# A change to a kernel

A Trainium2 kernel in raw Bass. Each change is traced through the code before it is run; then its result is given, and at the end why.

## The inputs

From the reference program:

~~~python
D_MODEL = 1024
BATCH = 1
SEQ = 512
DEPTH = 1
POOL_WIDTH = D_MODEL // 2
POOL_WINDOWS = (2, 4, 8, 16)
N_POOL_GROUPS = len(POOL_WINDOWS)
POOL_GROUP = POOL_WIDTH // N_POOL_GROUPS
HEAD_DIM = 64
N_HEADS = (D_MODEL // 2) // HEAD_DIM
N_KV = 2
HEADS_PER_KV = N_HEADS // N_KV
Q_WIDTH = N_HEADS * HEAD_DIM
KV_WIDTH = N_KV * HEAD_DIM
CMP_STRIDE = 16
CMP_BLOCK = 2 * CMP_STRIDE
CMP_HIDDEN = 4 * HEAD_DIM
SLC_BLOCK = 64
N_SELECT = 16
WINDOW = 512
Q_BLOCK = SLC_BLOCK
ALIBI_MAX = 8.0
MIX_SIZES = (POOL_WIDTH, Q_WIDTH, KV_WIDTH, KV_WIDTH, KV_WIDTH, KV_WIDTH, KV_WIDTH, KV_WIDTH, 3 * N_HEADS, 2 * D_MODEL)
MIX_IN = sum(MIX_SIZES)
V_SLOTS = (3, 5, 7)
D_FF = 2816
ALPHA = (2.0 * DEPTH) ** 0.25
BETA = (8.0 * DEPTH) ** -0.25
LN_EPS = 1e-5
NEG = -1e30
FORCE = 1e9
kernel_name = 'hybrid_pool_nsa_macaron_block'
~~~

The reference program's inputs, by name, type and shape:

~~~text
x: float32 [1, 512, 1024]
c: float32 [1, 1024]
ln_in_g: float32 [1024]
ln_in_b: float32 [1024]
w_ada: float32 [1, 1024, 9216]
b_ada: float32 [1, 9216]
ffn1_w_in: float32 [1, 1024, 5632]
ffn1_w_out: float32 [1, 2816, 1024]
ln1_g: float32 [1, 1024]
ln1_b: float32 [1, 1024]
w_mix_in: float32 [1, 1024, 3864]
pool_w: float32 [1, 4, 128, 128]
pool_scale: float32 [1, 512]
cmp_pos_k: float32 [1, 32, 64]
cmp_k_w1: float32 [1, 2048, 256]
cmp_k_w2: float32 [1, 256, 64]
cmp_pos_v: float32 [1, 32, 64]
cmp_v_w1: float32 [1, 2048, 256]
cmp_v_w2: float32 [1, 256, 64]
w_branch_a: float32 [1, 512, 1024]
w_branch_b: float32 [1, 512, 1024]
w_mix_out: float32 [1, 1024, 1024]
ln2_g: float32 [1, 1024]
ln2_b: float32 [1, 1024]
ffn2_w_in: float32 [1, 1024, 5632]
ffn2_w_out: float32 [1, 2816, 1024]
ln3_g: float32 [1, 1024]
ln3_b: float32 [1, 1024]
~~~

## The kernel

This version passes the check below. Parts that the changes do not touch are left out, as marked.

~~~python
import math
from contextlib import ExitStack
import numpy as np
import concourse.bass as bass
from concourse import mybir
F32 = mybir.dt.float32
F32R = mybir.dt.float32r
ALU = mybir.AluOpType
ACT = mybir.ActivationFunctionType
AX = mybir.AxisListType
P = 128
D = 1024
T = 512
KT = D // P
TT = T // P
F = 2816
FT = F // P
HEADS, HEAD = 8, 64
GROUPS = 2
HPG = HEADS // GROUPS
STRIDE = 16
N_CMP = T // STRIDE - 1
# ... lines 23 to 27 left out
NEG = -1e30
EPS = 1e-5
ALPHA = 2.0 ** 0.25
# ... lines 31 to 44 left out
C_BADA, C_LNG, C_LNB, C_PSCALE, C_C = 0, 72, 104, 136, 140
N_COLS = 148
LNS = 4
P_OFF = [0, 128, 384, 768]
P_LEN = 1280
# ... lines 50 to 56 stand in the diff
O_HHI = O_X + 4 * KT * T
O_HLO = O_HHI + 4 * KT * T
O_RAW = O_HLO + 4 * KT * T
# ... lines 60 to 62 left out
O_ACC = O_ADARAW + 3 * 2048
O_SCR = O_ACC + 3 * 4096
O_REGION = O_SCR + 4 * 2048
O_CONST = O_REGION + 2 * FT * 4 * T
# ... lines 67 to 73 stand in the diff
            return nc.alloc_sbuf_tensor_at(name, shape, dt, offset=offset)
        ctx.enter_context(nc.sbuf_tensor("whole", [P, 53200], F32))
        X = at("X", [P, KT, T], O_X)
        h_hi = at("h_hi", [P, KT, T], O_HHI, F32R)
        h_lo = at("h_lo", [P, KT, T], O_HLO, F32R)
# ... lines 79 to 81 left out
        ada_raw = at("ada_raw", [P, 3, 512], O_ADARAW)
        acc = at("acc", [P, 3, 1024], O_ACC)
        scr = at("scr", [P, 4, T], O_SCR)
# ... lines 85 to 91 stand in the diff
        V = at("V", [P, 2, TT, P], R + 12288)
        vT = at("vT", [P, 2, T], R + 16384)
        w1v = at("w1v", [P, PAIRS, 256], R)
# ... lines 95 to 119 left out
        ident = at("ident", [P, P], o)
        ones = at("ones", [P, P], o + 512)
        VC = at("VC", [P, P], o + 1024)
        colv = at("colv", [P, N_COLS], o + 1536)
        ada = at("ada", [P, 72], o + 2144)
        mod = at("mod", [P, 6, 8], o + 2432)
        cact = at("cact", [P, 8], o + 2624)
# ... lines 127 to 131 left out
        colp = at("colp", [P, 24], o + 4480)
        assert o + 4576 <= 229344
        psum = ctx.enter_context(nc.psum_tensor("psum", [P, 8, T], F32))
        def bank(n, w=T):
            return psum[:, n, 0:w]
        def sem(name):
            return ctx.enter_context(nc.semaphore(name))
        raw_landed = [sem(f"raw_landed{i}") for i in range(2)]
        ada_landed = [sem(f"ada_landed{i}") for i in range(3)]
        ada0_landed = [sem(f"ada0_landed{i}") for i in range(KT)]
# ... lines 142 to 147 left out
        split_done = sem("split_done")
        panels_used = sem("panels_used")
# ... lines 150 to 152 left out
        ada_acc_start = sem("ada_acc_start")
        ada_cols = sem("ada_cols")
        ada_taken = sem("ada_taken")
# ... lines 156 to 158 left out
        q_added = sem("q_added")
        sq_done = sem("sq_done")
        stats_ready = sem("stats_ready")
# ... lines 162 to 168 stand in the diff
        std_done = sem("std_done")
        mod_ready = sem("mod_ready")
        scaled = sem("scaled")
        xhat_done = sem("xhat_done")
        h_made = sem("h_made")
        h_hi_done = sem("h_hi_done")
        h_split = sem("h_split")
        x_scaled = sem("x_scaled")
        z_done = sem("z_done")
        tanh_done = sem("tanh_done")
        gated = sem("gated")
        hidden_made = sem("hidden_made")
        act_hi_done = sem("act_hi_done")
        act_split = sem("act_split")
        kv_blocks = sem("kv_blocks")
        act_evac = sem("act_evac")
# ... lines 185 to 225 left out
        N_ADA = {1: 6, "mix": 6, 2: 2}
# ... lines 227 to 236 left out
        def _(sp):
            def panel(p, src, width=1024, slot=None):
                need(sp, split_done, p - 1)
                sp.dma_start(raw[:, slot, 0:width], src).then_inc(raw_landed[slot], 16)
            def ada_unit(phase, step, q):
                u = ADA_BASE[phase] + N_ADA[phase] * step + q
                need(sp, ada_used, u - (2 if N_ADA[phase] == 6 else 1))
                col = (ADA_CHUNK[phase] + q // 2) * 1024 + (q % 2) * 512
                sp.dma_start(ada_raw[:, q % 3, :], ada_w[step, :, col:col + 512]).then_inc(
# ... lines 246 to 264 stand in the diff
                    step(it, False)
                ob = base + IN_PANELS
                with sp.Fori(0, 2) as it:
                    for m4 in range(4):
                        off = 0
                        for j, kn in enumerate(OUT_SPLIT):
                            i = 3 * m4 + j
                            panel(ob + 12 * it + i,
                                  ffn_out[n - 1, 4 * it + m4, :, off * P:(off + kn) * P],
                                  width=kn * P, slot=i % 2)
                            off += kn
# ... lines 276 to 285 stand in the diff
                p = B_MIX + i
                if name == "poolw":
                    panel(p, pool_w[:, :], width=512, slot=p % 2)
                else:
                    panel(p, mix_w[k8, :, :], slot=p % 2)
# ... lines 291 to 298 left out
            for i in range(3 * KT):
                branch_panel(i + 2)
                for q in range(2 * (i % 3), 2 * (i % 3) + 2):
                    ada_unit("mix", i // 3, q)
            for m in range(KT):
# ... lines 304 to 311 stand in the diff
        def _(gp):
            gp.memset(ones[:, :], 1.0).then_inc(memset_done, 1)
            def split(p, slot):
                gp.wait_ge(split_hi, p + 1)
                gp.tensor_tensor(w_lo[:, slot, :], raw[:, slot % 2, :], w_hi[:, slot, :].bitcast(F32),
                                 ALU.subtract).then_inc(split_done, 1)
            def splits(start, end):
# ... lines 319 to 321 left out
                with gp.Fori(head, tail) as it:
                    for slot in range(4):
                        split(4 * it + slot, slot)
                for p in range(4 * tail, end):
# ... lines 326 to 342 stand in the diff
                ws = slice(kk * P, (kk + 1) * P)
                pe.matmul(o_, w_hi[:, wslot, ws], xh, start=first, stop=False)
                pe.matmul(o_, w_hi[:, wslot, ws], xl, start=False, stop=False)
                return pe.matmul(o_, w_lo[:, wslot, ws], xh, start=False, stop=last)
            def panel_over_h(p, wslot, b, h_wait=None):
                pe.wait_ge(split_done, p + 1)
                for k in range(KT):
                    if h_wait is not None:
# ... lines 351 to 364 stand in the diff
                    for t in range(TT):
                        ins = pe.transpose(psum[:, 6 + i, t * P:(t + 1) * P],
                                           scr[:, i, t * P:(t + 1) * P], ident[:, :])
                    ins.then_inc(stats_ready, 1)
                for i in range(2):
                    pe.wait_ge(rows_made, 2 * L + i + 1)
# ... lines 371 to 403 stand in the diff
                                k += 1
                            ins.then_inc(panels_used, 1)
                out_tiles(0)
                out_tiles(1)
                pe.wait_ge(ada_taken, ada0 + N_ADA[n] // 2)
                norm_stats(1 if n == 1 else 3)
# ... lines 410 to 426 stand in the diff
                n = MIX8.index(name)
                b = n % 2
                if n in (2, 3):
                    pe.wait_ge(kv_blocks, 4 * (n - 1))
                if n > 3:
                    pe.wait_ge(act_evac, n - 3)
                p = pidx[name]
                panel_over_h(p, p % 4, b, h_wait)
# ... lines 435 to 464 left out
            pe.wait_ge(act_evac, MIX8.index("gate") - 1)
# ... lines 466 to 471 left out
            pe.wait_ge(act_evac, MIX8.index("q3") - 1)
# ... lines 473 to 561 left out
            for m in range(KT):
# ... lines 563 to 574 left out
                pe.wait_ge(split_done, p + 1)
# ... lines 576 to 579 left out
                for k in range(4):
                    ins = product(bank(b + 3), p % 4, 4 + k, o_hi[:, k, :], o_lo[:, k, :], k == 0, k == 3)
                ins.then_inc(panels_used, 1)
            pe.wait_ge(br_mixed, KT)
            pe.wait_ge(ada_used, ADA_BASE["mix"] + 8 * N_ADA["mix"])
# ... lines 585 to 591 stand in the diff
                for k in range(KT):
                    if m == 0:
                        pe.wait_ge(br_split, k + 1)
# ... lines 595 to 601 stand in the diff
        def _(act):
            chain = [0]
            def link(ins):
                chain[0] += 1
                ins.then_inc(act_chain, 1)
                act.wait_ge(act_chain, chain[0])
            def split(p, slot, filled):
                act.wait_ge(raw_landed[slot % 2], 16 * filled)
                need(act, panels_used, p - 3)
                act.activation(w_hi[:, slot, :], raw[:, slot % 2, :], ACT.Copy).then_inc(split_hi, 1)
            todo = [0]
            def split_before(used):
                while todo[0] < min(used + 3, N_PANELS):
                    p = todo[0]
                    split(p, p % 4, p // 2 + 1)
                    todo[0] += 1
            def wait_used(used):
                split_before(used)
                act.wait_ge(panels_used, used)
            def square(L, m):
# ... lines 622 to 624 left out
                else:
                    act.wait_ge(z_done, 8 * (L - 1) + m + 1)
                if m >= 2:
                    act.wait_ge(q_added, 7 * L + max(m - 2, 1))
                act.activation(scr[:, 2 + m % 2, :], X[:, m, :], ACT.Square).then_inc(sq_done, 1)
# ... lines 630 to 671 stand in the diff
                act.wait_ge(hidden_made, cb + FT)
                act.activation(act_hi[:, FT - 1, :], scr[:, (FT - 1) % 2, :], ACT.Copy).then_inc(act_hi_done, 1)
            act.dma_start(colv[:, :], cols[:, :]).then_inc(cols_landed, 16)
            act.dma_start(ident[:, :], ident_in[:, :]).then_inc(const_landed, 16)
# ... lines 676 to 679 left out
            act.activation(cact[:, :], colv[:, C_C:C_C + 8], ACT.Tanh, scale=0.5).then_inc(c_tanh, 1)
# ... lines 681 to 689 left out
            act.wait_ge(panels_used, B_MIX)
# ... lines 691 to 696 left out
            def taken(name):
                return B_MIX + MIX.index(name) + 1
            def k8_bank(name):
                return MIX8.index(name) % 2
            for g in range(4):
                wait_used(taken(f"u{g}"))
# ... lines 703 to 706 left out
                act.activation(pads[:, g % 2, 16:528], bank(k8_bank(f"u{g}")), ACT.Copy).then_inc(act_evac, 1)
                if g >= 1:
                    act.wait_ge(pool_delta, g + 1)
                    act.activation(pool_hi[:, g - 1, :], pads[:, 2 + (g - 1) % 2, 16:528],
# ... lines 711 to 724 stand in the diff
                wait_used(taken(f"q{j}"))
                act.activation(qT[:, j, :], bank(k8_bank(f"q{j}")), ACT.Copy, scale=HEAD ** -0.5).then_inc(act_evac, 1)
            act.wait_ge(cmp_shifted, 1)
            act.activation(Pc[:, :, :, 0:N_CMP], Pc[:, :, :, 0:N_CMP], ACT.Exp).then_inc(cmp_exp, 1)
            for br, name in enumerate(("kslc", "kwin")):
                wait_used(taken(name))
                act.activation(kT[:, br, :], bank(k8_bank(name)), ACT.Copy).then_inc(act_evac, 1)
            for g in range(4):
                act.wait_ge(pool_mixed, g + 1) if g < 3 else wait_used(taken("poolw"))
                act.activation(pool_hi[:, g, :], bank(4 + g % 2), ACT.Copy,
                               scale=colv[:, C_PSCALE + g:C_PSCALE + g + 1]).then_inc(poolout_hi, 1)
            for v, name in enumerate(("vslc", "vwin")):
                wait_used(taken(name))
                act.activation(vT[:, v, :], bank(k8_bank(name)), ACT.Copy).then_inc(act_evac, 1)
# ... lines 739 to 745 left out
            def take_turned(u):
                if u >= 2:
                    act.wait_ge(o_made, u - 1)
                for gi in (0, 2):
# ... lines 750 to 752 left out
                    act.activation(PT[:, u % 2, off:off + w], bank(PT_BANK[gi], w), ACT.Copy).then_inc(turned_act, 1)
            def take_head(h):
                j, g = h % HPG, h // HPG
                act.wait_ge(o_made, 2 * h + 2)
                act.activation(o_hi[64 * g:64 * g + 64, j, :], psum[64 * g:64 * g + 64, 6 + h % 2, :],
                               ACT.Copy).then_inc(o_hi_done, 1)
# ... lines 759 to 766 left out
            for m in range(KT):
                b = 4 * (m % 2)
                for q in range(2):
# ... lines 770 to 772 left out
                    act.activation(tab[:, m % 2, q, :], bank(b + q), ACT.Tanh, scale=0.5).then_inc(br_tanh, 1)
                act.wait_ge(br_mixed, m + 1)
                act.activation(mixed_hi[:, m, :], tab[:, m % 2, 0, :], ACT.Copy).then_inc(br_hi, 1)
# ... lines 776 to 787 left out
        def _(dve):
            chain = [0]
            def link(ins):
                chain[0] += 1
                ins.then_inc(dve_chain, 1)
                dve.wait_ge(dve_chain, chain[0])
# ... lines 794 to 806 left out
            def squares(L, m):
# ... lines 808 to 813 left out
                dve.tensor_tensor(scr[:, 1, :], a, scr[:, 2 + m % 2, :], ALU.add).then_inc(q_added, 1)
            def modulation(b, chunk):
# ... lines 816 to 819 left out
                dve.tensor_tensor(ada[:, 8 * chunk:8 * chunk + 8], colp[:, 0:8],
                                  colv[:, C_BADA + 8 * chunk:C_BADA + 8 * chunk + 8],
                                  ALU.add).then_inc(ada_taken, 1)
            def norm_columns(L):
                g = colv[:, C_LNG + 8 * L:C_LNG + 8 * L + 8]
                b = colv[:, C_LNB + 8 * L:C_LNB + 8 * L + 8]
                if L < 3:
                    sh = ada[:, 24 * L:24 * L + 8]
                    sc = ada[:, 24 * L + 8:24 * L + 16]
                    link(dve.tensor_scalar(mod[:, 5, :], sc, 1.0, None, ALU.add))
                    dve.tensor_tensor(mod[:, 0, :], mod[:, 5, :], g, ALU.mult)
                    link(dve.tensor_tensor(mod[:, 1, :], mod[:, 5, :], b, ALU.mult))
                    dve.tensor_scalar(mod[:, 2, :], g, ALPHA, None, ALU.mult)
                    dve.tensor_scalar(mod[:, 3, :], b, ALPHA, None, ALU.mult)
                    dve.tensor_tensor(mod[:, 1, :], mod[:, 1, :], sh, ALU.add).then_inc(mod_ready, 1)
                else:
                    dve.tensor_scalar(mod[:, 2, :], g, 1.0, None, ALU.mult)
                    dve.tensor_scalar(mod[:, 3, :], b, 1.0, None, ALU.mult).then_inc(mod_ready, 1)
            def norm(L):
# ... lines 839 to 848 left out
                dve.tensor_scalar(st[:, 3, :], st[:, 3, :], 0.0, EPS, ALU.max, ALU.add).then_inc(var_done, 1)
# ... lines 850 to 856 left out
                for i, row in enumerate((5, 7)):
                    if i:
                        dve.wait_ge(stats_small, L + 1)
                    dve.tensor_tensor(scr[:, i, :].rearrange("p (t c) -> p t c", c=P),
                                      ident[:, :].rearrange("p (o c) -> p o c", o=1).broadcast_to([P, TT, P]),
# ... lines 862 to 876 stand in the diff
                dve.wait_ge(ada_landed[q % 3], 16 * ada_slot_count(phase, step, q))
                a = acc[:, q // 2, (q % 2) * 512:(q % 2) * 512 + 512]
                if isinstance(step, int):
                    sc = cact[:, step:step + 1]
                else:
                    sc = cact[:, bass.ds(step, 1)]
                if isinstance(step, int) and step == 0:
                    dve.tensor_scalar(a, ada_raw[:, q % 3, :], sc, None, ALU.mult).then_inc(ada_used, 1)
                else:
                    dve.wait_ge(ada_used, u - N_ADA[phase] + 1)
                    dve.scalar_tensor_tensor(a, ada_raw[:, q % 3, :], sc, a, ALU.mult, ALU.add).then_inc(ada_used, 1)
            def feed_forward(n):
                base, cb = in_base(n), chunk_base(n)
                def lo(c, b):
                    dve.wait_ge(act_hi_done, cb + c + 1)
                    if isinstance(c, int):
                        hi, lo_ = act_hi[:, c, :], act_lo[:, c, :]
                    else:
# ... lines 895 to 917 stand in the diff
                    chunk(it, 0, False)
                    chunk(it, 1, False)
# ... lines 920 to 926 stand in the diff
                        modulation(6, gate_chunk + m)
                    if m == 0:
                        dve.wait_ge(ada_taken, cols0 + 1)
                        link(dve.tensor_scalar(mod[:, 4, :], ada[:, 8 * gate_chunk:8 * gate_chunk + 8], factor,
                                               None, ALU.mult))
                    if m == 3:
                        dve.wait_ge(ada_taken, cols0 + chunks)
                        dve.wait_ge(x_scaled, 8 * L)
                        norm_columns(L)
                    dve.wait_ge(panels_used, used(m))
                    dve.wait_ge(x_scaled, 8 * (L - 1) + m + 1)
                    dve.scalar_tensor_tensor(X[:, m, :], bank(4 + m % 2), mod[:, 4, m:m + 1], X[:, m, :],
                                             ALU.mult, ALU.add).then_inc(z_done, 1)
                    if m >= 1:
                        squares(L, m - 1)
                    sums(L, m)
                squares(L, KT - 1)
# ... lines 944 to 975 stand in the diff
            norm(1)
            norm_tiles(1)
            def taken(name):
                return B_MIX + MIX.index(name) + 1
            dve.wait_ge(h_split, 16)
# ... lines 981 to 984 left out
            for kv, name in enumerate(("kc", "vc")):
                dve.wait_ge(panels_used, taken(name))
# ... lines 987 to 996 left out
            for g, w in enumerate(WINDOWS):
                dve.wait_ge(act_evac, g + 1)
# ... lines 999 to 1003 left out
                step = 2
# ... lines 1005 to 1014 left out
                dve.tensor_tensor(s[:, 16:32], head, u[:, 16:32], ALU.subtract).then_inc(pool_delta, 1)
                if g >= 1:
                    dve.wait_ge(pool_hi_done, g)
                    dve.tensor_tensor(pool_lo[:, g - 1, :], pads[:, 2 + (g - 1) % 2, 16:528],
                                      pool_hi[:, g - 1, :].bitcast(F32), ALU.subtract).then_inc(pool_split, 1)
            dve.wait_ge(pool_hi_done, 4)
            dve.tensor_tensor(pool_lo[:, 3, :], pads[:, 3, 16:528],
                              pool_hi[:, 3, :].bitcast(F32), ALU.subtract).then_inc(pool_split, 1)
# ... lines 1023 to 1029 left out
            dve.scalar_tensor_tensor(scr[0:CROWS, 0, :], sq, 1.0, hb, ALU.add, ALU.mult).then_inc(cmp_act, 1)
# ... lines 1031 to 1134 left out
            for m in range(KT):
# ... lines 1136 to 1139 left out
                for q in range(2):
                    dve.wait_ge(br_tanh, 2 * m + q + 1)
                    dve.scalar_tensor_tensor(tab[:, m % 2, q, :], tab[:, m % 2, q, :], 1.0, bank(b + 2 + q),
                                             ALU.add, ALU.mult).then_inc(br_gated, 1)
                dve.wait_ge(br_gated, 2 * m + 2)
                dve.tensor_tensor(tab[:, m % 2, 0, :], tab[:, m % 2, 0, :], tab[:, m % 2, 1, :],
                                  ALU.add).then_inc(br_mixed, 1)
# ... lines 1147 to 1155 left out
def _tiles(w):
    K, N = w.shape
    return np.ascontiguousarray(w.reshape(K // P, P, N // P, P).transpose(2, 1, 0, 3)).reshape(N // P, P, K)
def _constants():
# ... lines 1160 to 1163 left out
    end = np.arange(N_CMP) * STRIDE + 2 * STRIDE - 1
    d = t[:, None] - end[None, :]
    slopes = 2.0 ** -np.arange(1.0, HEADS + 1)
    cb = np.where(d[:, None, :] < 0, NEG, -slopes[None, :, None] * d[:, None, :]).astype(np.float32)
    cb = cb.reshape(TT, P, HEADS, N_CMP).transpose(1, 0, 2, 3)
# ... lines 1169 to 1174 left out
def _mixer_columns():
    q0, kv0, g0 = 512, 1024, 1792
    br0 = g0 + 24
    at = {f"u{g}": np.arange(P) + P * g for g in range(4)}
# ... lines 1179 to 1181 left out
        at[n] = np.arange(P) + kv0 + P * i
# ... lines 1183 to 1187 left out
def kernel(**inputs):
# ... lines 1189 to 1193 left out
    arrays = {}
    arrays["xT"] = np.ascontiguousarray(a["x"][0].T.reshape(KT, P, T).transpose(1, 0, 2))
    arrays["cols"] = np.ascontiguousarray(np.concatenate(
        [column(a["b_ada"][0])] + [column(v) for v in (a["ln_in_g"], a["ln1_g"][0], a["ln2_g"][0], a["ln3_g"][0],
# ... lines 1198 to 1205 stand in the diff
    padded = np.concatenate([a["w_mix_in"][0], np.zeros((D, 1), np.float32)], axis=1)
    arrays["mix_w"] = _tiles(padded[:, cols])
    arrays["pool_w"] = np.ascontiguousarray(a["pool_w"][0].transpose(1, 0, 2)).reshape(P, 4 * P)
    heads = np.concatenate([np.concatenate([np.arange(64) + 64 * j, np.arange(64) + 64 * (4 + j)]) for j in range(4)])
    arrays["branch_w"] = np.concatenate([_tiles(a["w_branch_a"][0]), _tiles(a["w_branch_b"][0][heads])], axis=2)
    arrays["mixout_w"] = _tiles(a["w_mix_out"][0])
    arrays["w1"] = np.stack([a[n][0].reshape(PAIRS, P, 256).transpose(1, 0, 2) for n in ("cmp_k_w1", "cmp_v_w1")])
    arrays["w2"] = np.ascontiguousarray(
        np.stack([a[n][0].reshape(HID_T, P, HEAD) for n in ("cmp_k_w2", "cmp_v_w2")]).transpose(2, 0, 1, 3))
    arrays["pos"] = np.ascontiguousarray(
        np.stack([a[n][0].reshape(PAIRS, P).T for n in ("cmp_pos_k", "cmp_pos_v")], axis=1))
    arrays.update(_constants())
    nc = _bacc.Bacc("TRN2", target_bir_lowering=False, num_devices=1)
    ins = {}
    for name in arrays:
# ... lines 1221 to 1227 stand in the diff
    return np.ascontiguousarray(got.reshape(D, T).T).reshape(1, T, D)
~~~

## The check

Each version is built for the chip and then run in the instruction-level simulator with its race detector on. The run must end, and the outputs must be finite and agree with the reference within bounds. A version can fail by a data race, a semaphore race, a deadlock, NaN or inf, wrong values, a read of memory that it has not written, or a refusal by the build. The simulator fills memory that was never written with NaN and refuses most reads of bytes that still belong to an earlier tile.

## Change 1, to the kernel above

~~~diff
--- before.py
+++ after.py
@@ -50,7 +50,10 @@
 PT_OFF = [0, 512, 896, 1152]
 PT_GROUPS = [[0], [1], [2, 3]]
 PT_BANK = [4, 5, 0]
-ADA_DIRECT = 3
+FIRST = 6
+FIRST_PANELS = [[0, 1], [], [2], [], [3], [4], [5], [6]]
+POOL_NORM = 5
+LAST_ORDER = [0, 1, 5, 2, 3, 6, 4, 7]
 UNITS = [(h, br) for h in range(HEADS) for br in range(2)]
 SBUF_BASE = 16512
 O_X = SBUF_BASE
@@ -67,7 +70,7 @@
 def need(eng, sem, value):
     if not isinstance(value, int) or value > 0:
         eng.wait_ge(sem, value)
-def build(nc, xT, cols, ada_w, ffn_in, ffn_out, mix_w, pool_w, branch_w, mixout_w,
+def build(nc, xT, cols, ada_w, ada1, ffn_in, ffn_out, mix_w, pool_w, branch_w, mixout_w,
           w1, w2, pos, ident_in, dist_in, cbias_in, cmask_in, icnt_in, out):
     with ExitStack() as ctx:
         def at(name, shape, offset, dt=F32):
@@ -85,7 +88,8 @@
         hbuf = at("hbuf", [P, KT, T], O_REGION + 20480)
         act_hi = at("act_hi", [P, FT, T], O_REGION, F32R)
         act_lo = at("act_lo", [P, FT, T], O_REGION + FT * 2048, F32R)
-        ada_start = at("ada_start", [P, KT, 2048], O_REGION)
+        ada_first = [at(f"ada_first{k}", [P, KT, 2 * P], O_REGION + (8192 * k if k < 2 else 20480 + 8192 * k))
+                     for k in range(KT)]
         R = O_REGION
         qT = at("qT", [P, 4, T], R)
         kT = at("kT", [P, 2, T], R + 8192)
@@ -162,7 +166,14 @@
         stats_small = sem("stats_small")
         rows_made = sem("rows_made")
         rows_ready = sem("rows_ready")
-        ada_direct = sem("ada_direct")
+        rows_copied = sem("rows_copied")
+        first_step = sem("first_step")
+        first_acc = sem("first_acc")
+        first_cols = sem("first_cols")
+        first_summed = sem("first_summed")
+        first_mod = sem("first_mod")
+        xhat_pool = sem("xhat_pool")
+        pool_scaled = sem("pool_scaled")
         cmp_turned = sem("cmp_turned")
         cmp_hidden_T = sem("cmp_hidden_T")
         var_done = sem("var_done")
@@ -246,19 +257,20 @@
                     ada_landed[q % 3], 16)
             def feed_forward(n):
                 base = in_base(n)
-                def step(it, with_ada, with_panels=True):
+                def step(it, with_ada, started=0):
                     for j in range(4):
                         c = 2 * it + 2 + j // 2
-                        if with_panels:
+                        if j >= started:
                             panel(base + 4 * it + 4 + j, ffn_in[n - 1, c, j % 2, :, :], slot=j % 2)
                         if with_ada:
                             per = N_ADA[n]
                             for q in ([0, 1], [2], [3, 4], [5])[j]:
                                 if q < per:
                                     ada_unit(n, it, q)
-                for j in range(2 if n == 1 else 0, 4):
-                    panel(base + j, ffn_in[n - 1, j // 2, j % 2, :, :], slot=j % 2)
-                step(0, True)
+                if n == 2:
+                    for j in range(4):
+                        panel(base + j, ffn_in[n - 1, j // 2, j % 2, :, :], slot=j % 2)
+                step(0, True, 3 if n == 1 else 0)
                 with sp.Fori(1, KT) as it:
                     step(it, True)
                 with sp.Fori(KT, FT // 2 - 1) as it:
@@ -276,10 +288,10 @@
             for i in range(4):
                 sp.dma_start(X[:, 2 * i:2 * i + 2, :], xT[:, 2 * i:2 * i + 2, :]).then_inc(
                     x_landed[i], 16)
-            for j in range(2):
-                panel(j, ffn_in[0, 0, j, :, :], slot=j)
             for k in range(KT):
-                sp.dma_start(ada_start[:, k, :], ada_w[k, :, 0:2048]).then_inc(ada0_landed[k], 16)
+                for p in FIRST_PANELS[k]:
+                    panel(p, ffn_in[0, p // 2, p % 2, :, :], slot=p % 2)
+                sp.dma_start(ada_first[k][:, :, :], ada1[k, :, :, :]).then_inc(ada0_landed[k], 16)
             feed_forward(1)
             k8 = 0
             for i, name in enumerate(MIX):
@@ -304,8 +316,8 @@
                 p = B_MIXOUT + m
                 panel(p, mixout_w[m, :, :], slot=p % 2)
             feed_forward(2)
-            for m in range(KT):
-                sp.wait_ge(x_scaled, 8 * 3 + m + 1)
+            for i, m in enumerate(LAST_ORDER):
+                sp.wait_ge(x_scaled, 8 * 3 + i + 1)
                 sp.dma_start(out[m, :, :], X[:, m, :]).then_inc(out_stored, 16)
             sp.wait_ge(out_stored, 16 * KT)
         @block.gpsimd
@@ -326,17 +338,24 @@
                     split(p, p % 4)
             start = 0
             for L, end in enumerate((B_FFN1, B_MIX, B_FFN2)):
-                if end:
+                if L:
                     splits(start, end + 3)
-                else:
-                    for p in range(3):
-                        split(p, p)
-                start = end + 3
+                start = end + 3 if L else FIRST + 1
                 for m in range(KT):
+                    if L == 0:
+                        for p in FIRST_PANELS[m]:
+                            split(p, p % 4)
                     gp.wait_ge(h_hi_done, 8 * L + m + 1)
                     gp.tensor_tensor(h_lo[:, m, :], hbuf[:, m, :], h_hi[:, m, :].bitcast(F32),
                                      ALU.subtract).then_inc(h_split, 1)
             splits(start, N_PANELS)
+            gp.wait_ge(z_done, 8 * 3)
+            for m in range(POOL_NORM, KT):
+                gp.wait_ge(rows_copied, 2 * 1 + 1)
+                gp.tensor_tensor(X[:, m, :], X[:, m, :], scr[:, 2, :], ALU.mult).then_inc(pool_scaled, 1)
+                gp.wait_ge(rows_copied, 2 * 1 + 2)
+                gp.wait_ge(pool_scaled, m - POOL_NORM + 1)
+                gp.tensor_tensor(X[:, m, :], X[:, m, :], scr[:, 3, :], ALU.subtract).then_inc(xhat_pool, 1)
         @block.tensor
         def _(pe):
             def product(o_, wslot, kk, xh, xl, first, last):
@@ -351,14 +370,22 @@
                         pe.wait_ge(h_split, h_wait + k + 1)
                     ins = product(bank(b), wslot, k, h_hi[:, k, :], h_lo[:, k, :], k == 0, k == KT - 1)
                 ins.then_inc(panels_used, 1)
-            def turn_modulation(s, b, count, taken=None):
-                if taken is not None:
-                    pe.wait_ge(ada_taken, taken)
+            def turn_modulation(s, b, taken):
+                need(pe, ada_taken, taken)
                 for m in range(8):
                     ins = pe.transpose(psum[:, b + m // 4, (m % 4) * P:(m % 4) * P + P],
                                        acc[:, s, m * P:(m + 1) * P], ident[:, :])
-                if count:
-                    ins.then_inc(ada_cols, 1)
+                ins.then_inc(ada_cols, 1)
+            def turn_first(k):
+                pe.wait_ge(first_acc, 2 * (k + 1))
+                if k == 0:
+                    pe.wait_ge(rows_copied, 2)
+                if k >= 2:
+                    pe.wait_ge(first_summed, k - 1)
+                for q in range(4):
+                    ins = pe.transpose(psum[:, 6 + k % 2, q * P:(q + 1) * P],
+                                       acc[:, k % 2, q * P:(q + 1) * P], ident[:, :])
+                ins.then_inc(first_cols, 1)
             def norm_stats(L):
                 for i, added in enumerate((s_added, q_added)):
                     pe.wait_ge(added, 7 * (L + 1))
@@ -371,33 +398,46 @@
                     pe.matmul(bank(6 + i), ones[:, :], scr[:, i, :], start=True, stop=True).then_inc(rows_ready, 1)
             def feed_forward(n):
                 base, cb = in_base(n), chunk_base(n)
-                def chunk(it, c2, first=False):
+                def chunk(it, c2, b):
                     c = 2 * it + c2
-                    need(pe, hidden_made, cb + c - 1)
+                    need(pe, hidden_made, cb + c - 1 if b == 2 * c2 else 0)
                     for gu in range(2):
-                        panel_over_h(base + 2 * c + gu, 2 * c2 + gu, 2 * c2 + gu,
-                                     (0 if n == 1 else 16) if first and gu == 0 else None)
-                chunk(0, 0, True)
-                chunk(0, 1)
-                with pe.Fori(1, FT // 2) as it:
-                    chunk(it, 0)
-                    chunk(it, 1)
+                        panel_over_h(base + 2 * c + gu, 2 * c2 + gu, b + gu)
+                h0 = 0 if n == 1 else 16
+                if n == 1:
+                    turn_first(0)
+                for i in range(FIRST * KT):
+                    k, m = divmod(i, FIRST)
+                    if m == 0:
+                        if n == 1 and k + 1 < KT:
+                            turn_first(k + 1)
+                        pe.wait_ge(h_split, h0 + k + 1)
+                    if i % 8 == 0:
+                        pe.wait_ge(split_done, base + i // 8 + 1)
+                    ins = product(bank(m), (i // 8) % 4, i % 8, h_hi[:, k, :], h_lo[:, k, :], k == 0, k == KT - 1)
+                    if i % 8 == 7:
+                        ins.then_inc(panels_used, 1)
+                chunk(1, 1, 6)
+                with pe.Fori(2, FT // 2) as it:
+                    chunk(it, 0, 0)
+                    chunk(it, 1, 2)
                 ob = base + IN_PANELS
                 pe.wait_ge(ada_used, ADA_BASE[n] + 8 * N_ADA[n])
-                pe.wait_ge(act_split, cb + FT)
                 zb = 0 if n == 1 else 16
-                ada0 = 1 if n == 1 else 7
+                ada0 = 0 if n == 1 else 6
                 def out_tiles(it):
                     for m4 in range(4):
                         m = 4 * it + m4
                         if it == 0 and m4 < N_ADA[n] // 2:
-                            turn_modulation(m4, 6, True, ada0 + m4)
+                            turn_modulation(m4, 6, ada0 + m4)
                         if not isinstance(it, int) or m >= 2:
                             pe.wait_ge(z_done, zb + m - 1)
                         k = 0
                         for j, kn in enumerate(OUT_SPLIT):
                             i = 3 * m4 + j
                             pe.wait_ge(split_done, ob + 12 * it + i + 1)
+                            if it == 0 and m4 == 0:
+                                pe.wait_ge(act_split, cb + k + kn)
                             for kk in range(kn):
                                 ins = product(bank(4 + m4 % 2), i % 4, kk, act_hi[:, k, :],
                                               act_lo[:, k, :], k == 0, k == FT - 1)
@@ -410,17 +450,6 @@
             pe.wait_ge(memset_done, 1)
             pe.wait_ge(const_landed, 16 * 4)
             norm_stats(0)
-            for k in range(ADA_DIRECT):
-                pe.wait_ge(ada0_landed[k], 16)
-            pe.wait_ge(ada_acc_start, 1)
-            for c in range(16):
-                for k in range(ADA_DIRECT):
-                    ins = pe.matmul(psum[:, 5, c:c + 1], ada_start[:, k, c * P:(c + 1) * P], cact[:, k:k + 1],
-                                    start=(k == 0), stop=(k == ADA_DIRECT - 1))
-            ins.then_inc(ada_direct, 1)
-            pe.wait_ge(ada_acc_start, KT - ADA_DIRECT + 1)
-            turn_modulation(0, 0, False)
-            turn_modulation(1, 2, True)
             feed_forward(1)
             pidx = {name: B_MIX + i for i, name in enumerate(MIX)}
             def k8_panel(name, h_wait=None):
@@ -585,7 +614,7 @@
             for m in range(KT):
                 p = B_MIXOUT + m
                 if m < 3:
-                    turn_modulation(m, 6, True, 4 + m)
+                    turn_modulation(m, 6, 3 + m)
                 if m >= 2:
                     pe.wait_ge(z_done, 8 + m - 1)
                 pe.wait_ge(split_done, p + 1)
@@ -595,7 +624,7 @@
                     ins = product(bank(4 + m % 2), p % 4, k, mixed_hi[:, k, :], mixed_lo[:, k, :],
                                   k == 0, k == KT - 1)
                 ins.then_inc(panels_used, 1)
-            pe.wait_ge(ada_taken, 7)
+            pe.wait_ge(ada_taken, 6)
             norm_stats(2)
             feed_forward(2)
         @block.scalar
@@ -630,42 +659,66 @@
             def norm(L):
                 act.wait_ge(var_done, L + 1)
                 act.activation(st[:, 4, :], st[:, 3, :], ACT.Sqrt).then_inc(std_done, 1)
-                if L == 0:
-                    split_before(0)
-                act.wait_ge(mod_ready, L + 1)
+                if L in (0, 3):
+                    for i in range(2):
+                        act.wait_ge(rows_ready, 2 * L + i + 1)
+                        act.activation(scr[:, 2 + i, :], bank(6 + i), ACT.Copy).then_inc(rows_copied, 1)
+                if L:
+                    act.wait_ge(mod_ready, L + 1)
                 if L < 3:
                     def make_h(m):
                         act.wait_ge(xhat_done, 8 * L + m + 1)
+                        if L == 0:
+                            act.wait_ge(first_mod, m + 1)
                         act.activation(hbuf[:, m, :], X[:, m, :], ACT.Identity,
                                        bias=mod[:, 1, m:m + 1], scale=mod[:, 0, m:m + 1]).then_inc(h_made, 1)
-                    make_h(0)
+                    if L:
+                        make_h(0)
                     for m in range(KT):
-                        if m + 1 < KT:
+                        if L == 0:
+                            for p in FIRST_PANELS[m]:
+                                split(p, p % 4, p // 2 + 1)
+                                todo[0] += 1
+                            make_h(m)
+                        elif m + 1 < KT:
                             make_h(m + 1)
                         act.wait_ge(h_made, 8 * L + m + 1)
                         act.activation(h_hi[:, m, :], hbuf[:, m, :], ACT.Copy).then_inc(h_hi_done, 1)
-                for m in range(KT):
-                    act.wait_ge(xhat_done, 8 * L + m + 1)
+                if L == 0:
+                    act.wait_ge(mod_ready, 1)
+                for m in range(KT) if L < 3 else LAST_ORDER:
+                    if L == 3 and m >= POOL_NORM:
+                        act.wait_ge(xhat_pool, m - POOL_NORM + 1)
+                    else:
+                        act.wait_ge(xhat_done, 8 * L + m + 1)
                     act.activation(X[:, m, :], X[:, m, :], ACT.Identity,
                                    bias=mod[:, 3, m:m + 1], scale=mod[:, 2, m:m + 1]).then_inc(x_scaled, 1)
             def feed_forward(n):
                 base, cb = in_base(n), chunk_base(n)
-                def chunk(it, c2):
+                def chunk(it, c2, b=None):
                     c = 2 * it + c2
                     if not (isinstance(c, int) and c == 0):
                         act.wait_ge(hidden_made, cb + c)
                         act.activation(act_hi[:, c - 1, :] if isinstance(c, int) else
                                        act_hi[:, bass.ds(c - 1, 1), :].rearrange("p o t -> p (o t)"),
                                        scr[:, 1 - c2, :], ACT.Copy).then_inc(act_hi_done, 1)
-                    split(base + 2 * c + 3, (2 * c2 + 3) % 4, base // 2 + c + 2)
-                    act.wait_ge(panels_used, base + 2 * c + 1)
+                    if b is None:
+                        split(base + 2 * c + 3, (2 * c2 + 3) % 4, base // 2 + c + 2)
+                        act.wait_ge(panels_used, base + 2 * c + 1)
                     need(act, act_split, cb + c - 1)
-                    act.activation(scr[:, c2, :], bank(2 * c2), ACT.Tanh, scale=0.5).then_inc(tanh_done, 1)
-                    split(base + 2 * c + 4, 2 * c2, base // 2 + c + 3)
-                assert todo[0] == base + 3
-                chunk(0, 0)
-                chunk(0, 1)
-                with act.Fori(1, FT // 2) as it:
+                    act.activation(scr[:, c2, :], bank(2 * c2 if b is None else b), ACT.Tanh,
+                                   scale=0.5).then_inc(tanh_done, 1)
+                    if b is None:
+                        split(base + 2 * c + 4, 2 * c2, base // 2 + c + 3)
+                wait_used(base + FIRST)
+                for c in range(FIRST // 2):
+                    chunk(c // 2, c % 2, 2 * c)
+                p = base + 9
+                split(p, p % 4, p // 2 + 1)
+                act.wait_ge(panels_used, base + 7)
+                chunk(1, 1, 6)
+                split(p + 1, (p + 1) % 4, (p + 1) // 2 + 1)
+                with act.Fori(2, FT // 2) as it:
                     chunk(it, 0)
                     chunk(it, 1)
                 todo[0] = base + IN_PANELS + 3
@@ -711,14 +764,14 @@
                                    ACT.Copy).then_inc(pool_hi_done, 1)
             act.wait_ge(pool_delta, 5)
             act.activation(pool_hi[:, 3, :], pads[:, 3, 16:528], ACT.Copy).then_inc(pool_hi_done, 1)
-            wait_used(taken("gate"))
-            act.activation(vT[:, 0, :], bank(k8_bank("gate")), ACT.Tanh, scale=0.5).then_inc(act_evac, 1)
             act.wait_ge(cmp_hidden, 1)
             hb = psum[0:CROWS, 2, :]
             sq = scr[0:CROWS, 1, :]
             act.activation(sq, hb, ACT.Square).then_inc(cmp_sq, 1)
             act.wait_ge(cmp_arg, 1)
             act.activation(sq, sq, ACT.Tanh, scale=GELU_A).then_inc(cmp_tanh, 1)
+            wait_used(taken("gate"))
+            act.activation(vT[:, 0, :], bank(k8_bank("gate")), ACT.Tanh, scale=0.5).then_inc(act_evac, 1)
             wait_used(taken("q0"))
             act.activation(qT[:, 0, :], bank(k8_bank("q0")), ACT.Copy, scale=HEAD ** -0.5).then_inc(act_evac, 1)
             for j in range(1, 4):
@@ -862,15 +915,23 @@
                                       st[:, row, :].rearrange("p (t o) -> p t o", o=1).broadcast_to([P, TT, P]),
                                       ALU.mult).then_inc(rows_made, 1)
             def normalize_tile(L, m):
-                if m < KT:
-                    dve.wait_ge(rows_ready, 2 * L + 1)
-                    dve.tensor_tensor(X[:, m, :], X[:, m, :], bank(6), ALU.mult).then_inc(scaled, 1)
+                if m < (POOL_NORM if L == 3 else KT):
+                    if L:
+                        dve.wait_ge(rows_ready, 2 * L + 1)
+                    else:
+                        dve.wait_ge(rows_copied, 1)
+                    dve.tensor_tensor(X[:, m, :], X[:, m, :], bank(6) if L else scr[:, 2, :],
+                                      ALU.mult).then_inc(scaled, 1)
                 if m >= 1:
-                    dve.wait_ge(rows_ready, 2 * L + 2)
+                    if L:
+                        dve.wait_ge(rows_ready, 2 * L + 2)
+                    else:
+                        dve.wait_ge(rows_copied, 2)
                     dve.wait_ge(scaled, 8 * L + m)
-                    dve.tensor_tensor(X[:, m - 1, :], X[:, m - 1, :], bank(7), ALU.subtract).then_inc(xhat_done, 1)
+                    dve.tensor_tensor(X[:, m - 1, :], X[:, m - 1, :], bank(7) if L else scr[:, 3, :],
+                                      ALU.subtract).then_inc(xhat_done, 1)
             def norm_tiles(L):
-                for m in range(KT + 1):
+                for m in range((POOL_NORM if L == 3 else KT) + 1):
                     normalize_tile(L, m)
             def ada_unit(phase, step, q):
                 u = ADA_BASE[phase] + N_ADA[phase] * step + q
@@ -895,23 +956,24 @@
                         hi = act_hi[:, bass.ds(c, 1), :].rearrange("p o t -> p (o t)")
                         lo_ = act_lo[:, bass.ds(c, 1), :].rearrange("p o t -> p (o t)")
                     dve.tensor_tensor(lo_, scr[:, b, :], hi.bitcast(F32), ALU.subtract).then_inc(act_split, 1)
-                def chunk(it, c2, with_ada):
+                def chunk(it, c2, with_ada, b=None):
                     c = 2 * it + c2
                     if not (isinstance(c, int) and c == 0):
                         lo(c - 1, 1 - c2)
                     dve.wait_ge(tanh_done, cb + c + 1)
-                    dve.scalar_tensor_tensor(scr[:, c2, :], scr[:, c2, :], 1.0, bank(2 * c2),
+                    b0 = 2 * c2 if b is None else b
+                    dve.scalar_tensor_tensor(scr[:, c2, :], scr[:, c2, :], 1.0, bank(b0),
                                              ALU.add, ALU.mult).then_inc(gated, 1)
                     if with_ada:
                         per = N_ADA[n] // 2
                         for q in range(per * c2, per * c2 + per):
                             ada_unit(n, it, q)
                     dve.wait_ge(gated, cb + c + 1)
-                    dve.wait_ge(panels_used, base + 2 * c + 2)
-                    dve.tensor_tensor(scr[:, c2, :], scr[:, c2, :], bank(2 * c2 + 1), ALU.mult).then_inc(hidden_made, 1)
-                chunk(0, 0, True)
-                chunk(0, 1, True)
-                with dve.Fori(1, KT) as it:
+                    dve.wait_ge(panels_used, base + (FIRST if b is not None and b < FIRST else 2 * c + 2))
+                    dve.tensor_tensor(scr[:, c2, :], scr[:, c2, :], bank(b0 + 1), ALU.mult).then_inc(hidden_made, 1)
+                for c in range(4):
+                    chunk(c // 2, c % 2, True, 2 * c)
+                with dve.Fori(2, KT) as it:
                     chunk(it, 0, True)
                     chunk(it, 1, True)
                 with dve.Fori(KT, FT // 2) as it:
@@ -920,7 +982,7 @@
                 lo(FT - 1, (FT - 1) % 2)
             def residual(L, gate_chunk, factor, used):
                 chunks = 1 if L == 3 else 3
-                cols0 = {1: 1, 2: 4, 3: 7}[L]
+                cols0 = {1: 0, 2: 3, 3: 6}[L]
                 for m in range(KT):
                     if m < chunks:
                         dve.wait_ge(ada_cols, cols0 + m + 1)
@@ -944,32 +1006,44 @@
             dve.wait_ge(c_tanh, 1)
             link(dve.scalar_tensor_tensor(cact[:, :], cact[:, :], 1.0, colv[:, C_C:C_C + 8], ALU.add, ALU.mult))
             dve.tensor_scalar(cact[:, :], cact[:, :], 0.5, None, ALU.mult).then_inc(ada_acc_start, 1)
-            a01 = acc[:, 0:2, :].rearrange("p s c -> p (s c)")
             for m in range(KT):
                 sums(0, m)
                 if m >= 1:
                     squares(0, m)
+            g0, b0 = colv[:, C_LNG:C_LNG + 8], colv[:, C_LNB:C_LNB + 8]
+            dve.tensor_scalar(mod[:, 2, :], g0, ALPHA, None, ALU.mult)
+            dve.tensor_scalar(mod[:, 3, :], b0, ALPHA, None, ALU.mult).then_inc(mod_ready, 1)
+            def first_sums(k):
+                dve.wait_ge(ada0_landed[k], 16)
+                if k >= 2:
+                    dve.wait_ge(first_cols, k - 1)
+                for r in range(KT):
+                    a = acc[:, k % 2, (r % 2) * 2 * P:(r % 2) * 2 * P + 2 * P]
+                    w = ada_first[k][:, r, :]
+                    if r < 2:
+                        ins = dve.tensor_scalar(a, w, cact[:, r:r + 1], None, ALU.mult)
+                    else:
+                        dve.wait_ge(first_step, (KT - 2) * k + r - 1)
+                        ins = dve.scalar_tensor_tensor(a, w, cact[:, r:r + 1], a, ALU.mult, ALU.add)
+                    ins.then_inc(first_step if r < KT - 2 else first_acc, 1)
+            def first_columns(k):
+                dve.wait_ge(first_cols, k + 1)
+                link(dve.tensor_reduce(colp[:, 0:2], bank(6 + k % 2).rearrange("p (a s c) -> p s a c", a=2, s=2),
+                                       AX.XY, ALU.add))
+                link(dve.tensor_tensor(ada[:, k:16:8], colp[:, 0:2], colv[:, C_BADA + k:C_BADA + 16:8], ALU.add))
+                link(dve.tensor_scalar(mod[:, 5, k:k + 1], ada[:, 8 + k:9 + k], 1.0, None, ALU.add))
+                dve.tensor_tensor(mod[:, 0, k:k + 1], mod[:, 5, k:k + 1], g0[:, k:k + 1], ALU.mult)
+                dve.scalar_tensor_tensor(mod[:, 1, k:k + 1], b0[:, k:k + 1], mod[:, 5, k:k + 1], ada[:, k:k + 1],
+                                         ALU.mult, ALU.add).then_inc(first_mod, 1)
+            first_sums(0)
             norm(0)
+            first_sums(1)
+            normalize_tile(0, 0)
             for k in range(KT):
-                normalize_tile(0, k)
-                if k >= ADA_DIRECT:
-                    dve.wait_ge(ada0_landed[k], 16)
-                    dve.wait_ge(ada_acc_start, k - ADA_DIRECT + 1)
-                    if k == ADA_DIRECT:
-                        ins = dve.tensor_scalar(a01, ada_start[:, k, :], cact[:, k:k + 1], None, ALU.mult)
-                    else:
-                        ins = dve.scalar_tensor_tensor(a01, ada_start[:, k, :], cact[:, k:k + 1], a01,
-                                                       ALU.mult, ALU.add)
-                    ins.then_inc(ada_acc_start, 1)
-            normalize_tile(0, KT)
-            dve.wait_ge(ada_direct, 1)
-            link(dve.tensor_tensor(ada[:, 0:16], psum[:, 5, 0:16], colv[:, C_BADA:C_BADA + 16], ALU.add))
-            dve.wait_ge(ada_cols, 1)
-            link(dve.tensor_reduce(colp[:, 0:16], psum[:, 0:4, :].rearrange("p b (m c) -> p (b m) c", c=P),
-                                   AX.X, ALU.add))
-            dve.tensor_tensor(ada[:, 0:16], ada[:, 0:16], colp[:, 0:16], ALU.add).then_inc(ada_taken, 1)
-            dve.wait_ge(ada_taken, 1)
-            norm_columns(0)
+                normalize_tile(0, k + 1)
+                if k + 2 < KT:
+                    first_sums(k + 2)
+                first_columns(k)
             feed_forward(1)
             ob1 = B_FFN1 + IN_PANELS
             residual(1, 2, 0.25, lambda m: ob1 + 3 * m + 3)
@@ -1198,8 +1272,11 @@
                                                       a["ln_in_b"], a["ln1_b"][0], a["ln2_b"][0], a["ln3_b"][0])]
         + [column(a["pool_scale"][0]), column(a["c"][0])], axis=1))
     arrays["ada_w"] = np.ascontiguousarray(a["w_ada"][0]).reshape(KT, P, 9 * D)
+    arrays["ada1"] = a["w_ada"][0][:, :2 * D].reshape(KT, P, 2, KT, P).transpose(3, 1, 0, 2, 4).reshape(KT, P, KT, 2 * P)
     def ffn_in(w):
-        return np.stack([_tiles(w[:, :F]), _tiles(w[:, F:])], axis=1)
+        panels = np.stack([_tiles(w[:, :F]), _tiles(w[:, F:])], axis=1).reshape(2 * FT, P, KT, P)
+        first = panels[:FIRST].transpose(2, 0, 1, 3).reshape(FIRST, KT, P, P).transpose(0, 2, 1, 3)
+        return np.concatenate([first, panels[FIRST:]]).reshape(FT, 2, P, D)
     arrays["ffn_in"] = np.stack([ffn_in(a["ffn1_w_in"][0]), ffn_in(a["ffn2_w_in"][0])])
     arrays["ffn_out"] = np.stack([_tiles(a["ffn1_w_out"][0]), _tiles(a["ffn2_w_out"][0])])
     cols = _mixer_columns()
@@ -1221,7 +1298,7 @@
         arrays[name] = np.ascontiguousarray(arrays[name])
         ins[name] = nc.dram_tensor(f"in_{name}", arrays[name].shape, F32, kind="ExternalInput").ap()
     out = nc.dram_tensor("out_0", (KT, P, T), F32, kind="ExternalOutput").ap()
-    build(nc, *[ins[n] for n in ("xT", "cols", "ada_w", "ffn_in", "ffn_out", "mix_w", "pool_w", "branch_w",
+    build(nc, *[ins[n] for n in ("xT", "cols", "ada_w", "ada1", "ffn_in", "ffn_out", "mix_w", "pool_w", "branch_w",
                                  "mixout_w", "w1", "w2", "pos", "ident", "dist", "cbias", "cmask", "icnt")], out)
     r = _run(nc, [{f"in_{n}": v for n, v in arrays.items()}], core_ids=[0])
     got = r.results[0]["out_0"]
~~~

### Trace

1. The diff in order.
- Constants: `ADA_DIRECT` goes; `FIRST = 6`, `FIRST_PANELS`, `POOL_NORM = 5`, `LAST_ORDER` arrive.
- `build` takes `ada1`; the `ada_first[k]` buffers replace `ada_start` in the region.
- Semaphores: `rows_copied`, `first_step`, `first_acc`, `first_cols`, `first_summed`, `first_mod`, `xhat_pool`, `pool_scaled` are new; `ada_direct` goes.
- SP: panels 0 to 6 are interleaved with eight `ada_first` loads; the last store follows `LAST_ORDER`.
- GpSimd: splits of the first panels inside L = 0; normalization of tiles 5 to 7 at L = 3.
- PE: `turn_first(k)` into banks 6 and 7; the first six FFN tiles run k-major in banks 0 to 5; chunk 3 uses banks 6 and 7; `ada_taken` targets drop by one.
- ACT: row copies to `scr[:, 2:4]`, new `make_h` order, the first four chunks by bank, the gate moved later.
- DVE: `first_sums`, `first_columns`, normalization from `scr` at L = 0.
- Host: `ada1` and the reordered `ffn_in`.

2. Region layout. `ada_first[0]` holds region bytes 0 to 8192, `ada_first[1]` 8192 to 16384, and k = 2 starts at 20480 + 16384 = 36864. `hbuf` lies at 20480 to 36864. k = 7 ends at 20480 + 57344 + 8192 = 86016, below 2·22·2048 = 90112. No overlap.

3. Row copies. ACT writes `scr[:, 2 + i, :]` after `act.wait_ge(rows_ready, 2 * L + i + 1)`. At L = 0 the earlier users of those slots are the squares, consumed under `q_added`. PE reaches `rows_ready` only after waiting for the sums (`pe.wait_ge(added, 7 * (L + 1))`), so the copies come after the square readers. DVE then reads them behind `rows_copied` 1 and 2. This closes.

4. Does `first_sums` keep its chains? r = 0..5 increment `first_step` (6 per k), and r = 6, 7 increment `first_acc` (2 per k). For k = 0, r = 2 waits for 1 and r = 7 waits for 6, which is the completion of r = 5, its own half's predecessor. For k = 1, r = 2 waits for 7. For k = 2 the buffer `acc[:, 0]` is rewritten after `first_cols` reaches 1, so the transposes of k = 0 have finished. Correct.

5. Does dropping every wait on `ada_acc_start` expose `cact`? Its last writer and its new readers are all on DVE. The Trainium skill warns that a same-engine read-after-write needs a wait; `sums` and `squares` stand between, partly in left-out lines. The printed lines do not settle whether a wait on one of their completions is there. Possible only, and left open.

6. `turn_first`. Its waits are:
`pe.wait_ge(first_acc, 2 * (k + 1))`, `rows_copied` 2 when k = 0, and for k >= 2 `pe.wait_ge(first_summed, k - 1)`.
k = 0: `first_acc` reaches 2 after `first_sums(0)`; ACT has copied both rows out of banks 6 and 7; the transposes write bank 6 and `first_cols` becomes 1. k = 1: `first_acc` 4 after `first_sums(1)`; bank 7 is written; `first_cols` becomes 2. k = 2: the wait is for `first_summed >= 1`.

7. Who increments `first_summed`? The natural place is the reader of banks 6 and 7, in `first_columns`:
`link(dve.tensor_reduce(colp[:, 0:2], bank(6 + k % 2)..., AX.XY, ALU.add))`.
`link` does `ins.then_inc(dve_chain, 1)`, which is another semaphore. The next two instructions are also under `link`. The `mod[:, 0, k:k + 1]` product increments nothing, and the last instruction ends in `.then_inc(first_mod, 1)`. `first_sums` increments only `first_step` or `first_acc`.

8. Could another line do it? The name `first_summed` is introduced by this diff, so a left-out line, being untouched, cannot use it. Among the printed lines it occurs twice: its creation and the PE wait. No increment exists, so its value stays 0.

9. When does PE meet it? In `feed_forward(1)`, `turn_first(0)` runs first. At i = 0 (k = 0, m = 0) `turn_first(1)` runs, then PE waits for `h_split` 1 and `split_done` 1, and issues i = 0..5 into banks 0 to 5. At i = 6 (k = 1, m = 0) `turn_first(2)` is called and PE stops at `first_summed >= 1`. Only six products are issued; panel 0 needs eight, so `panels_used` is still 0.

10. Can the other engines free it?
- DVE: loop k = 0 does `first_sums(2)` (its `first_cols` 1 is met) and `first_columns(0)`. k = 1 does `first_sums(3)` (`first_cols` 2 is met) and `first_columns(1)`. k = 2 calls `first_sums(4)`, which waits for `first_cols` 3, and that needs `turn_first(2)`. DVE stops.
- ACT: tiles m = 0 and 1 get their `first_mod`; at m = 2 panel 2 is split and `make_h(2)` waits for `first_mod` 3. It stops.
- GpSimd: after h tiles 0 and 1, it waits for `h_hi_done` 3.
- SP: its panels wait on `split_done`, so it stops as well.
All engines are then waiting and nothing in flight increments `first_summed`.

11. Does anything fail before that? The order up to the stall:
- bank 6 is overwritten after `rows_copied` 2, and DVE reads bank 6 after `first_cols` 1 while PE writes bank 7, a different bank;
- products use banks 0 to 5;
- w slots 0 to 2 are filled once, with no reuse;
- `mod[:, 0]` and `mod[:, 1]` columns are read by ACT after `first_mod`, whose increment sits on the later DVE instruction of an in-order queue.
Nothing on that stretch is unordered in the printed lines.

12. Operand legality of the new pieces. The `tensor_reduce` input is one bank viewed as two columns by two by 128, reduced over a and c into `colp[:, 0:2]`. `ada[:, k:16:8]` picks 2 columns, and `colv[:, C_BADA + k:C_BADA + 16:8]` picks 2. One PSUM input per DVE instruction. The GpSimd products touch only SBUF (`X` and `scr`). No refusal shows.

13. Later parts are never reached. Briefly, GpSimd takes tiles 5 to 7 after `z_done` 24, and `LAST_ORDER` counts `x_scaled` by position in both ACT and SP, so these match.

14. Weighing. The missing increment of `first_summed` stops PE at its seventh product on every schedule, and DVE, ACT, GpSimd and SP stop behind it. The `cact` read of step 5 is only a possible race and rests on unseen lines. The forecast is a hang.

Verdict before the run: it deadlocks (chance of passing: 2 in 100).

### Result

The version deadlocked.

~~~text
DeadlockException: Deadlock detected!
simulate(): machine quiescent with 65 timeline(s) still parked — deadlock:
  core 0 I-1101: parked on SemWait { wait: SyncWait { sync_type: semaphore, id: 143, ant_name: Some("first_summed"), wait_mode: sem_ge_imm, wait_value: Some(1), wait_reg: None }, receive_overhead_ns: 29 }
  core 0 I-1120: parked on Dev
~~~

## Trying a fix

Steps 7 to 9 found it: I-1101 awaits `first_summed` 1, which nothing increments; the message is cut after I-1120. The reduce must signal. Behind it, ACT splits panels 7 and 8 before its first tanh, while SP places them behind `ada_used` 2 and 3: those splits must follow.

~~~diff
--- before.py
+++ after.py
@@ -711,9 +711,10 @@
                     if b is None:
                         split(base + 2 * c + 4, 2 * c2, base // 2 + c + 3)
-                wait_used(base + FIRST)
+                split_before(base + FIRST - 2)
+                act.wait_ge(panels_used, base + FIRST)
                 for c in range(FIRST // 2):
                     chunk(c // 2, c % 2, 2 * c)
-                p = base + 9
-                split(p, p % 4, p // 2 + 1)
+                for p in range(base + 7, base + 10):
+                    split(p, p % 4, p // 2 + 1)
                 act.wait_ge(panels_used, base + 7)
                 chunk(1, 1, 6)
@@ -1029,6 +1030,7 @@
             def first_columns(k):
                 dve.wait_ge(first_cols, k + 1)
-                link(dve.tensor_reduce(colp[:, 0:2], bank(6 + k % 2).rearrange("p (a s c) -> p s a c", a=2, s=2),
-                                       AX.XY, ALU.add))
+                dve.tensor_reduce(colp[:, 0:2], bank(6 + k % 2).rearrange("p (a s c) -> p s a c", a=2, s=2),
+                                  AX.XY, ALU.add).then_inc(first_summed, 1)
+                dve.wait_ge(first_summed, k + 1)
                 link(dve.tensor_tensor(ada[:, k:16:8], colp[:, 0:2], colv[:, C_BADA + k:C_BADA + 16:8], ALU.add))
                 link(dve.tensor_scalar(mod[:, 5, k:k + 1], ada[:, 8 + k:9 + k], 1.0, None, ALU.add))
~~~

The reduce raises `first_summed` to k + 1, so `turn_first(k)` at k - 1 follows the read of its bank, and DVE waits on that count in place of `link`. ACT now splits only through base + 6 before three tanh operations; DVE can use the first ada units, SP can issue panel 7, and splits base + 7 to base + 9 follow in order. The moved gate evacuation rests on left-out lines and is the main remaining risk. Chance of passing: 80 in 100.

The patched version failed with a data race.

~~~text
PsumBankConflict: PSUM bank conflict (core 0): Activation READ(psum) and the earlier DVE READ(psum) both use PSUM bank 6, partitions 0-31, and nothing orders them: the earlier instruction is DVE instruction #951 and engine Activation is only synchronized with DVE instructions through #948. Two engines may not access one 2048-byte PSUM bank within the same 32-partition quadrant at the same time, reads included and whether or not their bytes overlap (here partitions 0-127 on DVE and 0-127 on Activation): the bank is one single-ported RAM per partition and the hardware does not arbitrate. On trn2 the NEFF runs to completion and NRT reports TRAINIUM_NC_ERROR_TYPE_PSUM_COLLISION (NRT_EXEC_COMPLETED_WITH_ERR, code 1004), a colliding read can return corrupted data and a colliding Activation or DVE write is mostly dropped; measured for every pairing of a PE write, an Activation read or write and a DVE read or write in one block, clean across quadrants and across banks. Order the two with a semaphore wait, or put them on different banks. (neuron-cc's scheduler fences such pairs, in a pass con
~~~

### A second try, on top of the first

The first try fell short of nothing in its own cause: both stalls are gone, and a fault they hid shows. Activation's read of bank 6 is unordered after DVE instruction #951; it is synchronized only through #948. The text is cut at "in a pass con". The likely place is L = 3, the only printed one where both engines read the rows: ACT copies `bank(6 + i)` after `rows_ready` 7 and 8, and `normalize_tile` reads `bank(6)` and `bank(7)` behind the same counts. The change's new copies set this off. A repair must separate the readers in both banks. At L = 0 DVE already reads `scr` behind `rows_copied`; doing so at L = 3, with counts 3 and 4, leaves ACT the only reader and keeps the Pool tiles.

~~~diff
--- before.py
+++ after.py
@@ -917,18 +917,20 @@
                                       ALU.mult).then_inc(rows_made, 1)
             def normalize_tile(L, m):
+                direct = L in (1, 2)
+                copied = 2 if L == 3 else 0
                 if m < (POOL_NORM if L == 3 else KT):
-                    if L:
+                    if direct:
                         dve.wait_ge(rows_ready, 2 * L + 1)
                     else:
-                        dve.wait_ge(rows_copied, 1)
-                    dve.tensor_tensor(X[:, m, :], X[:, m, :], bank(6) if L else scr[:, 2, :],
+                        dve.wait_ge(rows_copied, copied + 1)
+                    dve.tensor_tensor(X[:, m, :], X[:, m, :], bank(6) if direct else scr[:, 2, :],
                                       ALU.mult).then_inc(scaled, 1)
                 if m >= 1:
-                    if L:
+                    if direct:
                         dve.wait_ge(rows_ready, 2 * L + 2)
                     else:
-                        dve.wait_ge(rows_copied, 2)
+                        dve.wait_ge(rows_copied, copied + 2)
                     dve.wait_ge(scaled, 8 * L + m)
-                    dve.tensor_tensor(X[:, m - 1, :], X[:, m - 1, :], bank(7) if L else scr[:, 3, :],
+                    dve.tensor_tensor(X[:, m - 1, :], X[:, m - 1, :], bank(7) if direct else scr[:, 3, :],
                                       ALU.subtract).then_inc(xhat_done, 1)
             def norm_tiles(L):
~~~

At L = 3 only ACT now reads banks 6 and 7 after the row matmuls, and DVE waits for `rows_copied` 3 and 4, the counts GpSimd already uses. ACT's copies wait on nothing from `normalize_tile`, so no cycle arises, and both engines only read `scr[:, 2:4]` afterwards. The values are copied unchanged in F32. What remains is a further collision resting on left-out lines, which looks less likely than a pass. Chance of passing: 86 in 100.

The patched version passed the check.

The run confirms that the three edits together pass; the patched version was not run on a chip. The `first_summed` increment cures the deadlock, and the `scr` reads at L = 3 cure the bank collision, at the price that DVE there waits for ACT's copies. No run tested the later splits alone. The stall that they remove is read from the code, with `ADA_BASE[1]`, which is left out, taken as 0.

## Why change 1 failed

Two rules decide the case. The first comes from the code: a wait needs an increment that reaches its value, and `link` raises only `dve_chain`. Before the change no transposes alternated over banks 6 and 7 in this phase, so no such wait was needed. With the increment on the `tensor_reduce`, the PE wait is satisfied on completion of the read that it guards, and DVE's wait on the same semaphore orders the read of `colp`.

The second is in the Trainium skill's page on PSUM: two engines may not access one bank in the same quadrant at once, two reads included. Before the change DVE alone read the broadcast rows; ACT's new copies at L = 3 added a second reader.

A chip would hang on the first fault as well: the Trainium skill's page on hangs names unsatisfiable semaphore waits as a cause. On the second, that page on PSUM gives a collision error and possibly wrong data.

The trace in hindsight. Steps 7 and 8 decided the first fault, and steps 9 and 10 place the stall correctly: six products are issued before PE parks.

Step 3 closed the row copies after looking at L = 0 alone, though ACT also makes them at L = 3. Step 13 passed over the second fault. It compared the counts of `z_done`, `x_scaled` and `LAST_ORDER` for the last normalization, and did not ask which engines read the row banks there. The deadlocked run could not test that part. The run of the first patch did.

Step 5 left the `cact` read open on left-out lines. The patched version adds no wait there and passed, so the race detector found no fault in it.

Nor did the trace follow `wait_used(base + FIRST)` into the splits of panels 7 and 8 against SP's order. With `ADA_BASE[1]` at 0, those lines close a second cycle: ACT waits for panel 7 before its first tanh, SP issues panel 7 only after `ada_used` 2, and DVE uses its first ada unit only after `tanh_done` 1. No message shows this stall.

To carry over. When a change adds a semaphore to guard reuse of a PSUM bank, find the instruction whose completion increments it and count that against the first wait; a chain helper that increments its own semaphore does not supply it. When a change adds a reader of a bank, look for every access by another engine to the same bank and quadrant, and find the wait that orders the two; waiting on the same producer does not.
